# A change to a kernel

A Trainium2 kernel in raw Bass. Each change is traced through the code before it is run; then its result is given, and at the end why.

## The inputs

From the reference program:

~~~python
D_MODEL = 1024
BATCH = 1
SEQ = 256
DEPTH = 2
MEM_LEN = 256
HEAD_DIM = 64
LRU_WIDTH = 256
LRU_BLOCKS = 4
LRU_BLOCK = LRU_WIDTH // LRU_BLOCKS
CONV_WIDTH = 4
LRU_C = 8.0
FOX_HEADS = 8
FOX_WIDTH = FOX_HEADS * HEAD_DIM
RET_HEADS = 4
RET_WIDTH = RET_HEADS * HEAD_DIM
MIX_WIDTH = LRU_WIDTH + FOX_WIDTH + RET_WIDTH
SPLIT_SIZES = (LRU_WIDTH, LRU_WIDTH, FOX_WIDTH, FOX_WIDTH, FOX_WIDTH, FOX_HEADS, RET_WIDTH, RET_WIDTH, RET_WIDTH, RET_WIDTH)
IN_WIDTH = sum(SPLIT_SIZES)
CROSS_HEADS = 4
CROSS_HEAD_DIM = D_MODEL // CROSS_HEADS
D_FF = ((8 * D_MODEL + 3 * 256 - 1) // (3 * 256)) * 256
Q_BLOCK = 128
RET_CHUNK = 128
ROPE_THETA = 10000.0
EPS = 1e-6
DEPTH_2 = 1
D_MIX = D_MODEL
N_HEADS = 8
N_KV_HEADS = 2
D_ATTN = N_HEADS * HEAD_DIM
D_KV = N_KV_HEADS * HEAD_DIM
WINDOW = 128
BLOCK = 128
D_GMLP = D_MIX - D_ATTN
CHUNK = 128
N_GMLP_GROUPS = 8
GMLP_GROUP_DIM = D_GMLP // N_GMLP_GROUPS
D_IN = D_ATTN + 2 * D_KV + 2 * D_GMLP
N_EXPERTS = 16
CAPACITY_FACTOR = 2
def setup_inputs(seed=0):
    out = dict(first_inputs(seed))
    for name, value in second_inputs(seed + 1).items():
        if name != "x":
            out[name + "_2"] = value
    return out
def setup_inputs(seed=0):
    import zlib
    import numpy as np
    out = dict(_drawn_inputs(seed))
    spreads = {}
    factors = {'b_rg': 8.0,
     'b_ig': 8.0,
     'post_ffn_g': 3.208,
     'b_ada_2': 6.329,
     'norm_pre_mix_2': 3.564,
     'norm_post_mix_2': 4.075,
     'sink_2': 64.0,
     'sgu_ln_g_2': 21.609,
     'sgu_ln_b_2': 200.0,
     'b_s_2': 5.673,
     'norm_out_attn_2': 5.071,
     'norm_out_gmlp_2': 5.338,
     'norm_post_ffn_2': 4.462}
    for name, (base, spread) in spreads.items():
        noise = np.random.default_rng([zlib.crc32(name.encode()), seed]).standard_normal(out[name].shape)
        drawn = base * np.exp(spread * noise) if base else spread * noise
        out[name] = __import__('jax').numpy.asarray(drawn.astype(out[name].dtype))
    for name, factor in factors.items():
        out[name] = (out[name] * factor).astype(out[name].dtype)
    return out
~~~

## The kernel

This version passes the check below. Parts that the changes do not touch are left out, as marked.

~~~python
from contextlib import ExitStack
import math
import numpy as np
import concourse.bass as bass
from concourse import mybir
F32 = mybir.dt.float32
I32 = mybir.dt.int32
F32R = mybir.dt.float32r
ALU = mybir.AluOpType
ACT = mybir.ActivationFunctionType
AX = mybir.AxisListType
EPS = 1e-6
# ... lines 13 to 26 left out
C_ONES, C_FREQ, C_IOTA, C_MASK, C_DEC, C_DIST = 128, 256, 288, 320, 576, 2112
NCONST = 2624
# ... lines 29 to 36 left out
        own = np.where(diff >= 0, np.exp(gamma[h] * np.maximum(diff, 0)), 0.0) / 8
# ... lines 38 to 49 left out
class Signals:
# ... lines 51 to 56 left out
    def up(self, family, *key, by=1):
        n = self.count[family] = self.count.get(family, 0) + by
        assert ((family, *key) not in self.value) if self.first else self.value[(family, *key)] == (family, n), (family, key)
        self.value[(family, *key)] = (family, n)
        return self.sem(family), by
    def step(self, family):
        self.count[family] = self.count.get(family, 0) + 1
        return self.sem(family), 1
# ... lines 65 to 68 left out
    def at(self, *name):
        family, n = self.value.get(name, (name[0], 1)) if self.first else self.value[name]
        return self.sem(family), n
# ... lines 72 to 76 left out
class Banks:
# ... lines 78 to 82 left out
    def take(self, name, hold):
        i = self.next % 4
        while i in self.held.values():
            i = (i + 1) % 4
        self.next = i + 1
        self.n[i] += 1
        self.uses[name] = (i, self.n[i])
        if hold:
            self.held[name] = i
        return i, self.n[i]
# ... lines 93 to 116 left out
    def step(self, n=1):
        for _ in range(n):
            for jobs in self.lanes:
                if jobs:
                    try:
                        next(jobs[0])
                    except StopIteration:
                        jobs.pop(0)
# ... lines 125 to 127 left out
GROUPS = ((0,), (1,), (2, 4, 6), (3, 5, 7))
# ... lines 129 to 141 left out
def memory(nc, ctx):
    M = Memory()
    def sb(name, shape, dt=F32, at=ctx):
        return at.enter_context(nc.sbuf_tensor(name, shape, dt))
    M.PS = ctx.enter_context(nc.psum_tensor("PS", [128, 8, 512], F32))
    with ExitStack() as dense:
        CN1 = sb("CN1", [128, NCONST + 512 + 3584 + 4096], F32, dense)
    sb("below", [128, NCONST + 4096 + 2048])
    M.SEL = sb("SEL", [128, 2, 512])
    sb("above", [128, 1024])
    C1, N1 = CN1[:, 0:NCONST + 4096], CN1[:, NCONST + 4096:NCONST + 8192]
    M.CST, M.AD = C1[:, 0:NCONST], [C1[:, NCONST + 256 * i:NCONST + 256 + 256 * i] for i in range(2)]
    J1 = C1[:, NCONST + 512:NCONST + 512 + 3584]
    M.ID = M.CST[:, 0:128]
    M.XN, M.GA = (N1[:, 2048 * i:2048 * i + 2048].rearrange("p (a b) -> p a b", a=2) for i in range(2))
    M.PP = [J1[:, 512 * i:512 + 512 * i] for i in range(3)]
    M.PQ = [J1[:, 1536 + 512 * i:2048 + 512 * i] for i in range(2)]
    M.JK = J1[:, 2560:3584]
    M.DG, M.D2, M.D3 = (M.JK[:, 256 * i:256 * i + 256] for i in range(1, 4))
    M.TEMP = [M.JK[:, 256 * i:256 * i + 256] for i in range(4)]
    M.SQ = M.JK[:, 256:768]
    M.PT = sb("PT", [128, PC["n"]])
    M.X = sb("X", [128, 2, 1024])
    M.WR = sb("WR", [128, 8, 16])
    M.T = sb("T", [128, 288])
    M.CSN = sb("CSN", [128, 4, 32])
    M.WF = sb("WF", [128, 8, 8])
    M.ONE = sb("ONE", [128, 8], F32R)
    M.FH, M.FL = (sb(n, [128, 64], F32R)[:, 0:64].rearrange("p (a b) -> p a b", a=8) for n in ("FH", "FL"))
    with ExitStack() as first:
        M.S = sb("S", [128, 10240], F32, first)
        M.BD = sb("BD", [128, 4, 128], F32, first)
        M.MEM = [sb(n, [128, 8, 256], F32R, first) for n in ("MEMh", "MEMl")]
        M.HT = [sb(n, [128, 8, 256], F32R, first) for n in ("HTh", "HTl")]
        M.W = sb("W", [128, 2048 * NW], F32, first)
        M.SLOT = [M.W[:, 2048 * i:2048 * i + 2048] for i in range(NW)]
        M.SLOT = M.SLOT[-1:] + M.SLOT[:-1]
        M.WH = [sb(f"WH{i}", [128, 2048], F32R, first) for i in (1, 0)][::-1]
        M.WL = [sb(f"WL{i}", [128, 2048], F32R, first) for i in range(2)]
        M.MX = [sb(n, [128, 8, 256], F32R, first) for n in ("MXh", "MXl")]
    M.XS = sb("XS", [128, 8, 512])
    sb("hidden", [128, 4096])
    HALF = sb("HALF", [128, BIG // 2])
    WB = sb("WB", [128, BIG * 5])
    BD = M.BD[:, :, :].rearrange("p a b -> p (a b)")
    M.WRG, M.FOLD, M.LC, M.LP = BD[:, 0:144], BD[:, 144:160], M.WF[:, :, :].rearrange("p a b -> p (a b)")[:, 0:16], M.DG
# ... lines 188 to 193 stand in the diff
    M.BIG = [WB[:, BIG * i:BIG * i + BIG] for i in range(5)]
    M.BIG.insert(1, C1[:, 320:320 + BIG])
    M.BIG.append(M.S[:, 0:BIG])
    M.HALVES = [CN1[:, 320 + BIG:320 + BIG + BIG // 2], HALF[:, :]]
# ... lines 198 to 202 left out
    M.GB = view(9216, 1024)
    M.XN1 = view(7168, 2, 1024)
    M.QT, M.KT, M.V = view(0, 4, 256), view(1024, 4, 256), view(2048, 2, 512)
    M.XC, M.LY = view(3072, 2, 256), view(3584, 2, 256)
    M.A1, M.A2, M.A3, M.A4 = (view(4096 + 512 * i, 2, 256) for i in range(4))
    M.LX = view(5120, 2, 259)
    M.RQ, M.RK, M.RV, M.RG = (view(6144 + 512 * i, 2, 256) for i in range(4))
    M.QR, M.KR, M.S1 = view(8192, 2, 256), view(8704, 2, 256), view(9216, 2, 256)
    M.R1, M.R2 = (v.rearrange("p (t h f) -> p t h f", t=2, h=4) for v in (M.DG, M.D2))
    M.ZF = [v[0:8, :] for v in (M.DG, M.D2, M.D3, M.JK[:, 0:256])]
    M.CN = M.MX[0][0:72, 6, :]
    M.ANG = M.S[:, 9728:9792].rearrange("p (t f) -> p t f", t=2)
    M.TURNS = M.S[:, 9792:9856].rearrange("p (t f) -> p t f", t=2)
    M.REST = M.S[:, 9856:9984].rearrange("p (s t f) -> p s t f", s=2, t=2)
    M.CQ, M.TMP = view(0, 8, 256), view(0, 2, 1024)
    M.TMP2, M.XS0 = view(8192, 2, 1024), view(7680, 8, 32)
    M.CV, M.CK = M.XN, N1[:, 2048:4096].rearrange("p (a b) -> p a b", a=8)
    M.A = [view(512 * i, 2, 256) for i in range(2)]
    M.AK = view(2048, 8, 128)
    M.AS = [M.AK[:, :, 32 * i:32 * i + 32] for i in range(4)]
    M.AW = [view(3072 + 2048 * i, 8, 256) for i in range(2)]
    M.K2, M.V2 = view(1024, 2, 256), view(1536, 2, 128)
    M.VG, M.UG = view(1792, 2, 512), view(2816, 2, 512)
    M.G1, M.G2 = view(3840, 2, 512), view(4864, 2, 512)
    M.WS, M.LN = view(5888, 8, 128), view(6912, 2, 512)
    M.AT, M.GM = view(7936, 2, 512), view(8960, 2, 512)
    M.HD = [view(4096 + 704 * i, 704) for i in range(2)]
    M.HH = [view(5504 + 704 * i, 22, 32) for i in range(2)]
    M.SG = [view(6912 + 256 * i, 256) for i in range(2)]
    M.R4 = view(7424, 2, 128)
    M.DN = [view(8192 + 1024 * i, 2, 512) for i in range(2)]
    M.small, at = {}, 0
    for name, n in (("mhalf", 1), ("warm", 1), ("zero", 1), ("ss4", 4), ("ms", 2), ("rs", 2), ("rs2", 2), ("spl", 4),
                    ("sp1", 4), ("sp2", 4), ("sp3", 4), ("sp4", 4), ("sp5", 4), ("hb", 8), ("cs", 8), ("MT", 32),
                    ("gs", 16), ("bf", 2), ("snk", 8), ("nmx", 16), ("mxx", 16), ("sms", 16), ("rcp", 16), ("esk", 16),
                    ("st6", 12), ("mv", 4), ("s80", 8), ("s81", 8), ("s82", 8), ("s83", 8), ("s84", 8), ("posf", 2),
                    ("aff", 32), ("amx", 2), ("asm", 2)):
        M.small[name] = M.T[:, at:at + n]
        if name == "nmx":
            M.small["affs"] = M.T[:, at:at + 32]
        at += n
    return M
def tensor_program(e, C):
    up, at, same, M = C.sig.up, C.sig.at, C.sig.same, C.M
    PS, HT, MX, MEM, X, S = M.PS, M.HT, M.MX, M.MEM, M.X, M.S
    beside = Beside()
    C.units.begin()
    C.banks.begin()
    def take(name, hold=False):
        i, k = C.banks.take(name, hold)
        if k > 1:
            e.wait_ge(C.sig.sem(f"bank{i}"), k - 1)
        return PS[:, 4 + i, :]
    def free(*use):
        return C.free(use)
    def drop(name):
        C.banks.held.pop(name)
    def mm(o, l, r, start, stop):
        return e.matmul(o, l, r, start=start, stop=stop, skip_group_check=True)
    def mm3(o, l, r, start, stop):
        mm(o, l[0], r[0], start, False)
# ... lines 264 to 273 left out
        ps = two(take(to, hold=True))
# ... lines 275 to 287 left out
        ps = two(take(to, hold=True))
# ... lines 289 to 317 left out
    def turning(name, srcs, chunks):
        for k0 in range(0, chunks, 2):
            ps = two(take(("turn", name, k0)))
            for k in range(2):
                for t in range(2):
                    o, i = ps[:, k, 128 * t:128 * t + 128], srcs[t][:, 128 * (k0 + k):128 * (k0 + k) + 128]
                    ins = e.transpose(o, i, M.ID)
            ins.then_inc(*up("full", "turn", name, k0))
            yield
    def norming(name, rows=M.XN1, pad=0):
        for _ in range(1 + pad):
            yield
        e.wait_ge(*at("scaled_first", name, 1))
        e.wait_ge(*at("scaled_second", name, 1))
        yield from turning(name, [rows[:, 0, :], rows[:, 1, :]], 8)
    def busy(name, n):
        use = ("busy", *name)
        ps = take(use)
        for _ in range(n):
            ins = mm(ps[:, 0:256], M.ID, M.CST[:, 0:256], True, True)
        ins.then_inc(*C.freed(*use))
    def turn_tile(name, t):
        e.wait_ge(*at("scaled_first", name, t))
        e.wait_ge(*at("scaled_second", name, t))
        for b in range(4):
            ps = two(PS[:, b, :])
            for k in (b, b + 4):
                ins = e.transpose(ps[:, k // 4, 128 * t:128 * t + 128], M.XN1[:, t, 128 * k:128 * k + 128], M.ID)
# ... lines 346 to 379 left out
        ps, acc, ones = take(("ada", n)), products(i, M), M.CST[:, C_ONES:C_ONES + 128]
# ... lines 381 to 389 left out
    def mixer(l):
# ... lines 391 to 483 left out
        def ret_s(c):
            ps = [take(("rs", l, h)) for h in (2 * c, 2 * c + 1)]
            if c == 0:
                e.wait_ge(*free("turn", ("tq", l), 0))
                e.wait_ge(*free("turn", ("tk", l), 0))
            for i, po in enumerate((0, 64)):
                mm(ps[i][:, 0:256], M.KR[po:po + 64, c, 0:128], M.QR[po:po + 64, c, :], True, True)
            for i, po in enumerate((0, 64)):
                mm(ps[i][:, 256:384], M.KR[po:po + 64, c, 128:256], M.QR[po:po + 64, c, 128:256], True, True).then_inc(
                    *up("full", "rs", l, 2 * c + i))
        def ret_v(h):
            P = M.PP[(12 * l + 8 + h) % 3]
            e.wait_ge(*free("rs", l, h))
# ... lines 497 to 502 left out
            mm(o1, P[:, 256:384], v1, False, True).then_inc(*up("ret", l, h))
# ... lines 504 to 523 left out
        if l == 0:
            beside.finish(memory)
            e.wait_ge(*free("turn", ("mem",), 6))
# ... lines 527 to 558 left out
        e.wait_ge(*free("turn", ("ret", l), 0))
# ... lines 560 to 642 left out
    def second():
# ... lines 644 to 673 left out
        def turned(h):
            P = M.PP[h % 3]
            e.wait_ge(*(at("pt_out", "second", h - 1) if h else at("yfree", "ffn", 1, 1, 0)))
            e.wait_ge(*at("exp", "second", h))
# ... lines 678 to 707 left out
        beside.add(heads)
        proj_t("w_in_2", 0, 1, HT, ("q2", 1))
        for j, (name, n) in enumerate((("v", 0), ("v", 1), ("u", 0), ("u", 1))):
# ... lines 711 to 717 stand in the diff
            e.wait_ge(*at("vn", t))
            for g in range(8):
                ins = mm(ps[:, 64 * g:64 * g + 64], M.WS[:, g, :], M.VG[:, t, 64 * g:64 * g + 64], True, True)
            ins.then_inc(*up("full", "sgu", t))
            beside.step()
        beside.finish(heads)
        ps = take(("lc",))
        e.wait_ge(*at("wr"))
        e.wait_ge(*at("gs"))
# ... lines 727 to 746 stand in the diff
        out_unit("w_out_2", 0, 0, y)
        out_unit("w_out_2", 0, 1, y, last=True)
    second()
    e.wait_ge(*at("cst"))
    def turn_x(t):
        e.wait_ge(*at("x", "mix2", t, 1))
        for a in range(2):
            ps = take(("x_t", t, a))
            for k in range(4):
                ins = e.transpose(ps[:, 128 * k:128 * k + 128], X[:, t, :].rearrange("p (q k) -> p k q", k=8)[:, 4 * a + k, :], M.ID)
            ins.then_inc(*up("full", "x_t", t, a))
    def logit_parts(t):
        ps = take(("lgp", t))
        e.wait_ge(*at("wrg"))
        for k in range(8):
# ... lines 762 to 764 left out
            ins = mm(ps[g:g + 32, 0:128], M.WRG[:, 16 * k:16 * k + 32], M.HF[:, k, 128 * t:128 * t + 128], k < 4, k >= 4)
        ins.then_inc(*up("full", "lgp", t))
    turn_x(0)
    busy(("exp", 0), 2)
# ... lines 769 to 771 left out
    ps = take(("lg",))
    for t in range(2):
        e.wait_ge(*free("lgp", t))
        ins = mm(ps[:, 16 * t:16 * t + 16], M.LP[:, 128 * t:128 * t + 128], M.FOLD, True, True)
    ins.then_inc(*up("full", "lg"))
    aff = M.small["aff"]
    busy(("exp", 2), 3)
    ps = take(("aff_t",))
    e.wait_ge(*at("aff"))
# ... lines 781 to 810 stand in the diff
        i = place(C.loads)
        e.wait_ge(*at(f"b{i}", C.loads))
        C.loads += 1
# ... lines 814 to 829 left out
        ps = spare(("sg", ex))
# ... lines 831 to 834 left out
    def scatter(ex, hf):
        e.wait_ge(*at(f"dn{hf}", ex))
        e.wait_ge(*free("sg", ex))
        for t in range(2):
            ps = spare(("scat", ex, hf, t))
            mm(ps, M.SG[ex % 2][:, 128 * t:128 * t + 128], M.DN[ex % 2][:, hf, :], True, True).then_inc(
# ... lines 841 to 846 left out
    def scatter_last(ex):
        e.wait_ge(*free("sg", ex))
        for t in range(2):
            for hf in range(2):
                if t == 0:
                    e.wait_ge(*at(f"dn{hf}", ex))
                mm(PS[:, 2 * t + hf, :], M.SG[ex % 2][:, 128 * t:128 * t + 128], M.DN[ex % 2][:, hf, :], False, True).then_inc(
# ... lines 854 to 890 left out
    for ex in range(16):
        for m in range(2):
# ... lines 893 to 895 left out
            for k in range(8):
# ... lines 897 to 902 left out
                if (ex, m) == (1, 0):
                    e.wait_ge(*free("xs", k))
# ... lines 905 to 936 left out
def scalar_program(e, C):
    up, at, M, K = C.sig.up, C.sig.at, C.M, C.M.small
    PS, HT, MX, MEM, X = M.PS, M.HT, M.MX, M.MEM, M.X
    beside = Beside()
    step, now, free, freed = C.sig.step, C.sig.now, C.free, C.freed
# ... lines 942 to 968 left out
    def full(*use):
        e.wait_ge(*at("full", *use))
        i, _ = C.banks.uses[use]
        return PS[:, 4 + i, :]
# ... lines 973 to 978 left out
    def scaled(name, src=X, dst=M.XN1):
        for t in range(2):
            e.wait_ge(*at("rstd", name, t))
            e.activation(dst[:, t, 512:1024], src[:, t, 512:1024], ACT.Copy, scale=K["rs"][:, t:t + 1]).then_inc(
# ... lines 983 to 1178 left out
        ps = two(full("rg", l))
        e.wait_ge(*at("rot", l, 0, 1))
        e.activation(M.S1, ps, ACT.Tanh, scale=0.5).then_inc(*up("rg_tanh", l))
# ... lines 1182 to 1282 left out
    def second():
# ... lines 1284 to 1313 left out
        def step(i, between=None, *args):
            if 2 <= i < 10:
                turned(i - 2)
            if between:
                between(*args)
            if i < 8:
                scores(i)
# ... lines 1321 to 1330 left out
        def gelu_tanh(name, n):
            _, t1, t2 = gelu_views(name, n)
            e.wait_ge(*at("gelu_poly", name, n))
# ... lines 1334 to 1337 left out
        ps = full("kv2")
# ... lines 1339 to 1353 left out
        def half_scaled(name, src, rs):
            e.wait_ge(*at("rstd", name, 0))
            e.activation(src[:, 0, :], src[:, 0, :], ACT.Copy, scale=rs[:, 0:1]).then_inc(*up("scaled_second", name, 0))
# ... lines 1357 to 1370 left out
    squares(("exp",), X, ("x", "mix2"), (0,))
# ... lines 1372 to 1374 left out
    squares(("exp",), X, ("x", "mix2"), (1,))
# ... lines 1376 to 1379 left out
        ins = e.activation(o, o, ACT.Exp, bias=K["amx"][:, t:t + 1], accum_out=K["asm"][:, t:t + 1])
    ins.then_inc(*up("aexp"))
    def xs_out(k, o, i):
# ... lines 1383 to 1390 stand in the diff
            e.wait_ge(*at("turned", ex - 2))
        e.wait_ge(*at("gu", ex, 0))
        for hf in range(2):
            e.activation(M.HD[ex % 2][:, 352 * hf:352 * hf + 352], PS[:, hf, 0:352], ACT.Tanh, scale=0.5).then_inc(
                *up("h_tanh", ex, hf))
        if ex == 0:
            for k in range(0, 8, 2):
                xs_out(k, M.XS[:, k, 32:512], full("xs", k)[:, 32:512]).then_inc(*freed("xs", k))
        ps = full("sg", ex)
# ... lines 1400 to 1405 left out
def vector_program(e, C):
    up, at, M, K = C.sig.up, C.sig.at, C.M, C.M.small
    PS, HT, MX, MEM, X = M.PS, M.HT, M.MX, M.MEM, M.X
    beside = Beside()
    now, free, freed, same = C.sig.now, C.free, C.freed, C.sig.same
# ... lines 1411 to 1416 left out
    def step():
        return C.sig.step("dve_step")
    def own():
        e.wait_ge(*now("dve_step"))
    def ts(o, i, s1, s2, o1, o2=None):
        return e.tensor_scalar(o, i, s1, None, o1) if o2 is None else e.tensor_scalar(o, i, s1, s2, o1, o2)
    def stt(o, a, s, b, o1, o2):
        return e.scalar_tensor_tensor(out=o, in0=a, scalar=s, in1=b, op0=o1, op1=o2)
    def low(m):
        i = m % 2
        e.wait_ge(*at("high", m))
        e.tensor_tensor(M.WL[i][:, :], M.SLOT[m % NW], M.WH[i][:, :].bitcast(F32),
                        ALU.subtract).then_inc(*up("low", m))
        done.add(m)
    def low_half(m, p):
        i, c = m % 2, slice(1024 * p, 1024 * p + 1024)
        e.wait_ge(*at("high", m))
        e.tensor_tensor(M.WL[i][:, c], M.SLOT[m % NW][:, c], M.WH[i][:, c].bitcast(F32),
                        ALU.subtract).then_inc(*(up("low", m) if p else up("low", m, "half")))
# ... lines 1436 to 1456 left out
    def full(*use):
        e.wait_ge(*at("full", *use))
        i, _ = C.banks.uses[use]
        return PS[:, 4 + i, :]
    def mean_square(name, ready, t, out):
        e.wait_ge(*ready)
        stt(K["ms"][:, t:t + 1], K["ss4"][:, 2 * t:2 * t + 1], EPS, K["ss4"][:, 2 * t + 1:2 * t + 2], ALU.add, ALU.add).then_inc(
            *up(out, *name, t))
    def norm_head(name, src=X, dst=M.XN1, together=False, between=None):
# ... lines 1466 to 1470 left out
        for t in range(2):
# ... lines 1472 to 1474 left out
            ts(dst[:, t, 0:512], src[:, t, 0:512], K["rs"][:, t:t + 1], None, ALU.mult).then_inc(*up("scaled_first", name, t))
    def normed(name, gain):
        for k in range(8):
            e.wait_ge(*at("hi", name, k))
            stt(HT[1][:, k, :], two(PS[:, k % 4, :])[:, k // 4, :], gain[:, k:k + 1], HT[0][:, k, :].bitcast(F32), ALU.mult, ALU.subtract).then_inc(
                *up("lo", name, k))
    def turning(name, dst, first, chunks, gain):
        for k0 in range(0, chunks, 2):
# ... lines 1483 to 1487 left out
            ins.then_inc(*freed("turn", name, k0))
# ... lines 1489 to 1501 left out
    def post_norm(y, gain, src=None, tmp=M.TMP, between=None, before_sum=None):
        for t in range(2):
# ... lines 1504 to 1517 left out
            for h in range(2):
                c = slice(512 * h, 512 * h + 512)
                e.wait_ge(*at("yfree", *y, t, h))
                stt(X[:, t, c], tmp[:, t, c], K["rs2"][:, t:t + 1], X[:, t, c], ALU.mult, ALU.add).then_inc(*up("x", *y, t, h))
    def modulation(i):
# ... lines 1523 to 1531 left out
        for k in range(1, 8):
# ... lines 1533 to 1535 left out
            stt(acc, w[:, k], K["cs"][:, k:k + 1], acc, ALU.mult, ALU.add).then_inc(*(up("ada_acc", ADA[i]) if k == 7 else step()))
        yield
    def ada_sum(i):
# ... lines 1539 to 1543 left out
        ps, sec, j = PS[:, 4 + i, :], n // 4, n % 4
# ... lines 1545 to 1554 left out
        stt(o, i, 1.0 if sec in (1, 4) else 0.0, b, ALU.add, ALU.add).then_inc(*freed("ada", n))
# ... lines 1556 to 1606 left out
    def rotary():
# ... lines 1608 to 1613 left out
        turn = 2 * np.pi
# ... lines 1615 to 1643 left out
    def mixer(l):
# ... lines 1645 to 1727 left out
        ps = two(full("lx", l))
# ... lines 1729 to 1816 left out
        ps = two(full("rg", l))
        e.wait_ge(*at("rg_tanh", l))
        stt(flat(M.RG), flat(M.S1), 1.0, flat(ps), ALU.add, ALU.mult).then_inc(*freed("rg", l))
# ... lines 1820 to 1822 left out
        for w, dst in (("tq", M.QR), ("tk", M.KR)):
# ... lines 1824 to 1826 left out
            ins.then_inc(*freed("turn", (w, l), 0))
# ... lines 1828 to 1843 left out
    def cross(l):
        def scores(h):
            P, col = M.PP[h % 3], 2 * h
            ps = two(full("cs", l, h))
            e.tensor_reduce(K["mxx"][:, col:col + 2], ps, AX.X, ALU.max).then_inc(*step())
# ... lines 1849 to 1857 left out
        def values(h):
            ps = two(full("co", l, h))
            e.wait_ge(*at("co_high", l, h))
            e.tensor_tensor(MX[1][:, 2 * h:2 * h + 2, :], ps, MX[0][:, 2 * h:2 * h + 2, :].bitcast(F32), ALU.subtract).then_inc(
# ... lines 1862 to 1881 left out
    def ffn(l):
        for n in range(11):
# ... lines 1884 to 1892 left out
            stt(flat(A), flat(A), 1.0, g, ALU.add, ALU.mult).then_inc(*freed("g", l, n))
# ... lines 1894 to 1900 left out
            stt(flat(A), flat(A), 0.5, u, ALU.mult, ALU.mult).then_inc(*freed("u", l, n))
            e.wait_ge(*at("f_hi", l, n))
            e.tensor_tensor(MX[1][:, 2 * i:2 * i + 2, :], A, MX[0][:, 2 * i:2 * i + 2, :].bitcast(F32), ALU.subtract).then_inc(
# ... lines 1904 to 1915 left out
        ins = e.tensor_copy(M.ONE[64 * i:64 * i + 64, :], M.ID[0:64, 0:8])
# ... lines 1917 to 1933 left out
    def second():
# ... lines 1935 to 1940 left out
        for k0 in (0, 4):
# ... lines 1942 to 1947 left out
            for k in range(k0, k0 + 4):
                e.wait_ge(*at("hi", ("mix2",), k))
                e.tensor_tensor(HT[1][:, k, :], M.TEMP[k % 4], HT[0][:, k, :].bitcast(F32), ALU.subtract).then_inc(*up("biased_low", k))
        def scores(h):
# ... lines 1952 to 1955 left out
            stt(P, M.CST[:, C_DIST:C_DIST + 512], float(2.0 ** -(h + 1)), PS[:, h % 2, :], ALU.mult, ALU.add).then_inc(*up("sc_out", "second", h))
# ... lines 1957 to 1959 left out
            e.tensor_reduce(K["mxx"][:, col:col + 2], two(P), AX.X, ALU.max).then_inc(*step())
            own()
            ts(K["nmx"][:, col:col + 2], K["mxx"][:, col:col + 2], K["snk"][:, h:h + 1], -1.0, ALU.max, ALU.mult).then_inc(*up("nmx", "second", h))
        def factors(h):
            col = 2 * h
            e.wait_ge(*at("exp", "second", h))
# ... lines 1966 to 1977 left out
        def head_step(i):
            if i < 8:
                scores(i)
            if 1 <= i < 9:
                factors(i - 1)
            if i >= 4 and i % 2 == 0:
                values(i - 4)
                values(i - 3)
# ... lines 1986 to 1988 left out
        def gelu_poly(name, n):
            y, t1, _ = gelu_views(name, n)
            e.wait_ge(*at("gelu_sq", name, n))
            ts(t1, t1, 0.044715, 1.0, ALU.mult, ALU.add).then_inc(*step())
            own()
            e.tensor_tensor(t1, t1, y, ALU.mult).then_inc(*up("gelu_poly", name, n))
        def gelu_out(name, n):
            y, _, t2 = gelu_views(name, n)
            e.wait_ge(*at("gelu_tanh", name, n))
            stt(y, t2, 1.0, y, ALU.add, ALU.mult).then_inc(*up("gelu", name, n))
        def layer_norm_head():
            e.wait_ge(*at("gelu", "v", 1))
            for t in range(2):
                e.bn_stats(K["st6"][:, 6 * t:6 * t + 6], M.VG[:, t, :]).then_inc(*step())
            own()
            for t in range(2):
                ins = e.bn_aggr(K["mv"][:, 2 * t:2 * t + 2], K["st6"][:, 6 * t:6 * t + 6])
            ins.then_inc(*step())
            own()
            ts(K["ms"], K["mv"][:, 1:4:2], 0.25, EPS, ALU.mult, ALU.add).then_inc(*up("ln_ms"))
# ... lines 2009 to 2018 stand in the diff
        e.tensor_tensor(M.GA[:, 0, :], M.GA[:, 0, :], M.GB, ALU.mult).then_inc(*up("ga_mix"))
        ps = full("kv2")
# ... lines 2021 to 2025 left out
        head_step(0)
        head_step(1)
        unit()
        head_step(2)
        head_step(3)
        unit()
        gelu_poly("v", 0)
        gelu_out("v", 0)
        head_step(4)
        head_step(5)
        unit()
        gelu_poly("v", 1)
# ... lines 2038 to 2051 stand in the diff
                            par("b_s", 0, 8).unsqueeze(2).broadcast_to([128, 8, 64]), ALU.add).then_inc(*freed("sgu", t))
        def gated(t):
            o = M.GM[:, t, :]
            e.wait_ge(*free("sgu", t))
            e.wait_ge(*at("gelu", "u", 1))
            stt(o, o, 0.5, M.UG[:, t, :], ALU.mult, ALU.mult).then_inc(*up("gated2", t))
        def half_square(name, src, ss, ms):
            e.tensor_tensor_reduce(M.XN[:, 1, 0:512], src[:, 1, :], src[:, 1, :], 1.0, 0.0, ALU.mult, ALU.add, ss).then_inc(*step())
            own()
            ts(ms[:, 1:2], ss, 1.0 / 512, EPS, ALU.mult, ALU.add).then_inc(*up("ms", name, 1))
        def half_scaled(name, src, rs):
# ... lines 2063 to 2071 stand in the diff
        e.wait_ge(*at("gm_sq"))
        ts(K["ms"][:, 0:1], K["ss4"][:, 0:1], 1.0 / 512, EPS, ALU.mult, ALU.add).then_inc(*up("ms", ("gm",), 0))
        head_step(10)
        e.wait_ge(*at("o2_out", 7))
        half_square(("at",), M.AT, K["ss4"][:, 3:4], K["amx"])
        half_scaled(("gm",), M.GM, K["rs2"])
        e.wait_ge(*at("at_sq"))
        ts(K["amx"][:, 0:1], K["ss4"][:, 1:2], 1.0 / 512, EPS, ALU.mult, ALU.add).then_inc(*up("ms", ("at",), 0))
        half_scaled(("at",), M.AT, K["rs"])
        e.tensor_copy(M.LC, full("lc")[:, 0:16]).then_inc(*freed("lc"))
        run_all(turning(("gm",), MX, 4, 4, par("nog2", 0, 4)))
# ... lines 2083 to 2087 left out
        ts(M.NID, M.ID[0:16, 0:16], -PICKED, None, ALU.mult)
        e.tensor_reduce(M.FOLD, M.ID.rearrange("p (g e) -> p e g", g=4)[:, 0:16, :], AX.X, ALU.add)
        e.tensor_tensor(M.WRG[:, 0:128].rearrange("p (k e) -> p k e", k=8), M.WR[:, :, :],
                        K["gs"][:, 8:16].unsqueeze(2).broadcast_to([128, 8, 16]), ALU.mult).then_inc(*up("wrg"))
# ... lines 2092 to 2106 left out
    for t in range(2):
        e.wait_ge(*at("rstd", ("exp",), t))
        c = slice(16 * t, 16 * t + 16)
        ins = stt(aff[:, c], lg[:, c], K["rs"][:, t:t + 1], M.LC, ALU.mult, ALU.add)
    ins.then_inc(*freed("lg"))
    e.wait_ge(*free("lg"))
    e.tensor_reduce(K["amx"], aff.rearrange("p (t e) -> p t e", t=2), AX.X, ALU.max).then_inc(*step())
# ... lines 2114 to 2119 left out
        ins = ts(K["aff"][:, 16 * t:16 * t + 16], K["aff"][:, 16 * t:16 * t + 16], K["asm"][:, t:t + 1], None, ALU.mult)
    ins.then_inc(*up("aff"))
    wk, m8, msk, pos = M.W1[0:16, 0, :], M.W1[0:16, 1, 0:8], M.W1[0:16, 2, :], M.W1[0:16, 3, :]
    at_ = full("aff_t")[0:16, 0:256]
    for i in range(4):
        src = wk if i else at_
        e.max(m8, src).then_inc(*step())
        own()
        e.match_replace(wk, m8, src, -1.0).then_inc(*(step() if i else freed("aff_t")))
        if i:
# ... lines 2130 to 2151 stand in the diff
    def xs_out(k, o, i):
# ... lines 2153 to 2160 stand in the diff
        for hf in range(2):
            o, g, u = M.HD[e2][:, 352 * hf:352 * hf + 352], PS[:, hf, 0:352], PS[:, 2 + hf, 0:352]
            e.wait_ge(*at("h_tanh", ex, hf))
            stt(o, o, 1.0, g, ALU.add, ALU.mult).then_inc(*up("gate", ex, hf))
            e.wait_ge(*at("gate", ex, hf))
            e.wait_ge(*at("gu", ex, 1))
            stt(o, o, 0.5, u, ALU.mult, ALU.mult).then_inc(*up("hidden", ex, hf))
# ... lines 2168 to 2171 left out
        if ex == 0:
            for k in range(1, 8, 2):
                xs_out(k, M.XS[:, k, 32:512], full("xs", k)[:, 32:512]).then_inc(*freed("xs", k))
# ... lines 2175 to 2190 left out
def gpsimd_program(e, C):
    up, at, M, K, D = C.sig.up, C.sig.at, C.M, C.M.small, C.D
    free = C.free
    def power(o, i, n):
        return e.tensor_tensor(o, i, K["mhalf"] if n == 1 else K["mhalf"].broadcast_to([128, n]), ALU.pow)
    def rstd(name, rs=K["rs"], ms=K["ms"]):
        for t in range(2):
            e.wait_ge(*at("ms", name, t))
            power(rs[:, t:t + 1], ms[:, t:t + 1], 1).then_inc(*up("rstd", name, t))
# ... lines 2200 to 2203 left out
    def gain(row, *to):
        e.dma_start(M.GB, row.broadcast_to([128, 1024])).then_inc(*up("gb", *to, by=16))
# ... lines 2206 to 2209 left out
    for l in range(2):
        rstd(("mix", l))
        e.wait_ge(*at("lo", ("mix", l), 7))
        e.dma_start(M.WF[:, :, :], D["w_in"][l][:, 2048:2056].rearrange("(k p) n -> p k n", p=128)).then_inc(*up("wf", l, by=16))
# ... lines 2214 to 2219 left out
        if l == 0:
            e.dma_start(M.WR[:, :, :], D["w_router_2"][0].rearrange("(p k) n -> p k n", k=8)).then_inc(*up("wr", by=16))
# ... lines 2222 to 2226 left out
        for n, (raw, res) in enumerate(((M.S1, M.RQ), (M.QR, M.RK))):
            x, o = (v.rearrange("p t (h s f) -> p t h s f", h=4, s=2) for v in (raw, res))
            e.wait_ge(*free("rk" if n else "rq", l))
            for s in range(2):
# ... lines 2231 to 2235 left out
                e.tensor_tensor(o[:, :, :, s], M.R1, M.R2, ALU.add if s else ALU.subtract).then_inc(*up("rot", l, n, s))
        e.wait_ge(*at("ret_var", l))
        power(K["s84"], K["s83"], 8).then_inc(*up("ret_rstd", l))
        e.wait_ge(*free("turn", ("ret", l), 0))
# ... lines 2240 to 2248 left out
        if l:
            e.wait_ge(*at("y", "cross", 1))
            for g in range(2):
                e.dma_start(M.GA[:, g, :], D["b_ada_2"][0:1, 2048 + 3072 * g:3072 + 3072 * g].broadcast_to([128, 1024])).then_inc(
                    *up("ga", *((0,) if g == 0 else ()), by=16))
# ... lines 2254 to 2257 left out
    e.wait_ge(*at("biased_low", 7))
    e.dma_start(M.WS, D["w_st"]).then_inc(*up("ws", by=16))
    e.dma_start(M.LN[:, 0, :], D["sgu_ln_g_2"][0:1, :].broadcast_to([128, 512])).then_inc(*up("ln", 0, by=16))
# ... lines 2261 to 2273 stand in the diff
    gain(D["norm_post_ffn_2"][0:1, :], "moe")
    post_rstd(("mix2",))
    rstd(("exp",))
    e.wait_ge(*free("pos_t"))
    for ex in range(16):
        if ex:
            e.wait_ge(*at("full", "sg", ex - 1))
        for t in range(2):
            c = 16 * t + ex
            ins = e.tensor_tensor(M.R4[:, t, :].rearrange("p (q c) -> p q c", q=4),
                                  M.SEL[:, t, 32 * ex:32 * ex + 32].unsqueeze(1).broadcast_to([128, 4, 32]),
                                  K["affs"][:, c:c + 1].unsqueeze(2).broadcast_to([128, 4, 32]), ALU.mult)
        ins.then_inc(*up("r4", ex))
    post_rstd(("moe",))
def sync_program(e, C, out):
    up, at, same, M, K, D = C.sig.up, C.sig.at, C.sig.same, C.M, C.M.small, C.D
    units = C.units.all
    def load_unit(m):
# ... lines 2292 to 2298 left out
        e.dma_start(M.SLOT[m % NW].rearrange("p (a b) -> p a b", a=a),
                    src.rearrange("(k p) n -> p k n", p=128)).then_inc(*up(f"w{m % NW}", m, by=16))
# ... lines 2301 to 2305 left out
    for t in range(2):
        e.dma_start(M.X[:, t, :], D["x"][0, 128 * t:128 * t + 128, :]).then_inc(*up(f"x{t}", by=16))
        for h in range(2):
            same(("x", t, h), (f"x{t}",))
    e.dma_start(M.CST[:, 0:128], D["consts"][:, 0:128]).then_inc(*up("id", by=16))
    load_unit(0)
    e.dma_start(M.PT[:, :], D["params"]).then_inc(*up("par", by=16))
    e.dma_start(K["posf"].bitcast(I32), D["positions_t"]).then_inc(*up("sm", 0, by=16))
    e.dma_start(K["bf"][0:8, :], D["fox_b_t"]).then_inc(*up("sm", 1, by=16))
    e.dma_start(K["snk"], D["sink_2"].broadcast_to([128, 8])).then_inc(*up("sm", by=16))
# ... lines 2316 to 2318 left out
    e.dma_start(M.CST[:, 128:NCONST], D["consts"][:, 128:NCONST]).then_inc(*up("cst", by=16))
    for t in range(2):
        e.dma_start(M.XN[:, t, :], D["mem"][0, 128 * t:128 * t + 128, :]).then_inc(*up(f"mem{t}", by=16))
        for h in range(2):
            same(("mem", t, h), (f"mem{t}",))
    for what, i in C.units.order[NW - 1:]:
# ... lines 2325 to 2354 left out
    for ex in range(16):
        for wname in ("w_gate_2", "w_up_2", "w_down_2"):
            w = D[wname][0, ex].rearrange("(p r) d -> p (r d)", p=128)
            for i in range(4):
                if c == EXTRA:
                    e.wait_ge(*at("full", "lg"))
                    e.wait_ge(*at("sq", ("exp",), 1, 1))
                    e.wait_ge(*at("ga_moe"))
                    for h in range(2):
                        lo = BIG * i + BIG // 2 * h
                        e.dma_start(M.HALVES[h], w[:, lo:lo + BIG // 2]).then_inc(*up(f"half{h}", by=16))
# ... lines 2366 to 2368 left out
                if (ex, wname, i) == (15, "w_down_2", 3):
                    for j, piece in enumerate(PIECES):
                        lo, hi = 512 * piece[0], 512 * piece[-1] + 512
                        e.dma_start(buf[:, lo:hi], w[:, BIG * i + lo:BIG * i + hi]).then_inc(*up(f"piece{j}", 0, by=16))
                    continue
                e.dma_start(buf, w[:, BIG * i:BIG * i + BIG]).then_inc(*up(sem, key, by=16))
    for t in range(2):
        for h in range(2):
            e.wait_ge(*at("x", "moe", t, h))
            e.dma_start(out[0, 128 * t:128 * t + 128, 512 * h:512 * h + 512], M.X[:, t, 512 * h:512 * h + 512]).then_inc(
# ... lines 2379 to 2382 left out
        self.M, self.D, self.sig = M, D, sig
        self.banks, self.units = Banks(), Units()
    def free(self, *use):
        use = use[0] if len(use) == 1 and isinstance(use[0], tuple) else use
        i, k = self.banks.uses[use]
        return self.sig.sem(f"bank{i}"), k
    def freed(self, *use):
        i, _ = self.banks.uses[use]
        return self.sig.sem(f"bank{i}"), 1
# ... lines 2392 to 2455 left out
~~~

## The check

Each version is built for the chip and then run in the instruction-level simulator with its race detector on. The run must end, and the outputs must be finite and agree with the reference within bounds. A version can fail by a data race, a semaphore race, a deadlock, NaN or inf, wrong values, a read of memory that it has not written, or a refusal by the build. The simulator fills memory that was never written with NaN and refuses most reads of bytes that still belong to an earlier tile.

## Change 1, to the kernel above

~~~diff
--- before.py
+++ after.py
@@ -188,6 +188,7 @@
     M.HF = N1[:, 0:2048].rearrange("p (a b) -> p a b", a=8)
     M.YA = N1[:, 0:2048].rearrange("p (a b) -> p a b", a=2)
     M.W1 = N1[:, 2048:3072].rearrange("p (a b) -> p a b", a=4)
+    M.SEL0, M.WIDE = ([C1[:, C_ONES + 32 * t:C_ONES + 32 * t + n] for t in range(2)] for n in (32, 128))
     M.NID = M.CSN[0:16, 0, 0:16]
     M.PLACE = [(11008 + BIG * i, 11008 + BIG * i + BIG) for i in range(5)]
     M.PLACE.insert(1, None)
@@ -711,7 +712,7 @@
             proj_r("w_in_2", 0, (5, 6, 3, 4)[j], HT, (name + "g", n))
         for t in range(2):
             if t == 0:
-                busy(("sgu",), 7)
+                busy(("sgu",), 5)
             ps = take(("sgu", t))
             if t == 0:
                 e.wait_ge(*at("ws"))
@@ -727,20 +728,20 @@
         for k in range(8):
             ins = mm(ps[:, 0:16], M.small["MT"][:, 16 + k:17 + k].broadcast_to([128, 128]), M.WR[:, k, :], k == 0, k == 7)
         ins.then_inc(*up("full", "lc"))
-        busy(("gm", 0), 6)
+        busy(("gm", 0), 3)
         e.wait_ge(*at("scaled_first", ("gm",), 1))
         e.wait_ge(*at("scaled_second", ("gm",), 0))
         for _ in turning(("gm",), [M.GM[:, 0, :], M.GM[:, 1, :]], 4):
             pass
-        busy(("gm", 1), 3)
+        busy(("gm", 1), 2)
         y = ("mix2",)
         e.wait_ge(*free("turn", ("gm",), 0))
-        e.wait_ge(*free("turn", ("gm",), 2))
         out_unit("w_out_2", 0, 2, y, of=("heads2",), start=True)
         e.wait_ge(*at("scaled_first", ("at",), 1))
         e.wait_ge(*at("scaled_second", ("at",), 0))
         for _ in turning(("at",), [M.AT[:, 0, :], M.AT[:, 1, :]], 4):
             pass
+        e.wait_ge(*free("turn", ("gm",), 2))
         out_unit("w_out_2", 0, 3, y)
         e.wait_ge(*free("turn", ("at",), 0))
         e.wait_ge(*free("turn", ("at",), 2))
@@ -781,30 +782,30 @@
     for t in range(2):
         ins = e.transpose(ps[0:16, 128 * t:128 * t + 128], aff[:, 16 * t:16 * t + 16], M.ID)
     ins.then_inc(*up("full", "aff_t"))
-    busy(("exp", 3), 11)
+    busy(("exp", 3), 12)
     ps = take(("pos_t",))
-    e.wait_ge(*at("pos"))
-    for t in range(2):
-        for j, by in ((3, M.ID[0:16, 0:16]), (2, M.NID)):
-            ins = mm(ps[:, 16 * t:16 * t + 16], M.W1[0:16, j, 128 * t:128 * t + 128], by, j == 3, j == 2)
+    for j, by, what in ((2, M.NID, "picked"), (3, M.ID[0:16, 0:16], "pos")):
+        e.wait_ge(*at(what))
+        for t in range(2):
+            ins = mm(ps[:, 16 * t:16 * t + 16], M.W1[0:16, j, 128 * t:128 * t + 128], by, j == 2, j == 3)
     ins.then_inc(*up("full", "pos_t"))
     busy(("exp", 4), 2)
-    def picked(ps, k, a, b):
+    def picked(ps, k, by):
         for t in range(2):
-            ins = mm(ps, X[:, t, :].rearrange("p (q k) -> p k q", k=8)[:, k, :], M.SEL[:, t, a:b], t == 0, t == 1)
+            ins = mm(ps, X[:, t, :].rearrange("p (q k) -> p k q", k=8)[:, k, :], by[t], t == 0, t == 1)
         return ins
     def gather_first(i):
         ps = take(("xs0", i))
         if i == 0:
             e.wait_ge(*at("sel0"))
-        for k in GROUPS[i]:
-            ins = picked(ps[:, 32 * k:32 * k + 32], k, 0, 32)
+        for j, k in enumerate(GROUPS[i]):
+            ins = picked(ps[:, 128 * j:128 * j + 128], k, M.WIDE)
         ins.then_inc(*up("full", "xs0", i))
     def gather(k):
         ps = take(("xs", k))
         if k == 0:
             e.wait_ge(*free("pos_t"))
-        picked(ps[:, 32:512], k, 32, 512).then_inc(*up("full", "xs", k))
+        picked(ps[:, 32:512], k, [M.SEL[:, t, 32:512] for t in range(2)]).then_inc(*up("full", "xs", k))
     C.loads = 0
     rest = 0
     def chunk():
@@ -1383,8 +1384,8 @@
         return e.activation(o, i, ACT.Identity, scale=K["gs"][:, 8 + k:9 + k], bias=K["MT"][:, 16 + k:17 + k])
     for i in (0, 2):
         ps = full("xs0", i)
-        for k in GROUPS[i]:
-            ins = xs_out(k, M.XS0[:, k, :], ps[:, 32 * k:32 * k + 32])
+        for j, k in enumerate(GROUPS[i]):
+            ins = xs_out(k, M.XS0[:, k, :], ps[:, 128 * j:128 * j + 32])
         ins.then_inc(*freed("xs0", i))
     for ex in range(16):
         if ex >= 2:
@@ -2009,10 +2010,14 @@
         def layer_norm():
             e.wait_ge(*at("ln_rs"))
             ts(K["rs"], K["rs"], 0.5, None, ALU.mult).then_inc(*step())
-            own()
+            e.wait_ge(*at("ln"))
             for t in range(2):
                 v = M.VG[:, t, :]
-                ts(v, v, K["mv"][:, 2 * t:2 * t + 1], K["rs"][:, t:t + 1], ALU.subtract, ALU.mult).then_inc(*up("ln_c", t))
+                stt(v, v, K["mv"][:, 2 * t:2 * t + 1], M.LN[:, 0, :], ALU.subtract, ALU.mult).then_inc(*step())
+            for t in range(2):
+                v = M.VG[:, t, :]
+                own()
+                stt(v, v, K["rs"][:, t:t + 1], M.LN[:, 1, :], ALU.mult, ALU.add).then_inc(*up("vn", t))
         unit()
         unit()
         e.wait_ge(*at("gb", "mix2"))
@@ -2038,14 +2043,12 @@
         gelu_out("v", 1)
         layer_norm_head()
         head_step(6)
+        layer_norm()
         head_step(7)
         unit()
         gelu_poly("u", 0)
-        layer_norm()
         gelu_out("u", 0)
         head_step(8)
-        gelu_poly("u", 1)
-        head_step(9)
         def spatial(t):
             ps = full("sgu", t)
             e.tensor_tensor(M.GM[:, t, :].rearrange("p (g c) -> p g c", g=8), ps.rearrange("p (g c) -> p g c", g=8),
@@ -2063,9 +2066,10 @@
             e.wait_ge(*at("rstd", name, 1))
             ts(src[:, 1, :], src[:, 1, :], rs[:, 1:2], None, ALU.mult).then_inc(*up("scaled_first", name, 1))
         spatial(0)
+        gelu_poly("u", 1)
+        spatial(1)
         gelu_out("u", 1)
         gated(0)
-        spatial(1)
         gated(1)
         e.wait_ge(*at("gated2", 1))
         half_square(("gm",), M.GM, K["ss4"][:, 2:3], K["ms"])
@@ -2130,22 +2134,22 @@
             own()
         else:
             e.wait_ge(*free("aff_t"))
-    ts(msk, wk, 0.0, None, ALU.is_lt).then_inc(*step())
-    own()
+    ts(msk, wk, 0.0, None, ALU.is_lt).then_inc(*up("picked"))
+    e.wait_ge(*at("picked"))
     e.tensor_tensor_scan(pos, msk, K["zero"][0:16, :].broadcast_to([16, 256]), 0.0, ALU.add, ALU.add).then_inc(*up("pos"))
     ps, iota = full("pos_t"), M.CST[:, C_IOTA:C_IOTA + 32]
     for t in range(2):
-        ins = ts(M.SEL[:, t, 0:32], iota, ps[:, 16 * t:16 * t + 1], K["rs"][:, t:t + 1], ALU.is_equal, ALU.mult)
+        ins = ts(M.SEL0[t], iota, ps[:, 16 * t:16 * t + 1], K["rs"][:, t:t + 1], ALU.is_equal, ALU.mult)
     ins.then_inc(*up("sel0"))
     for t in range(2):
-        sel = M.SEL[:, t, 32:512].rearrange("p (e c) -> p e c", e=15)
-        ins = e.tensor_tensor(sel, ps[:, 16 * t + 1:16 * t + 16].unsqueeze(2).broadcast_to([128, 15, 32]),
-                              iota.unsqueeze(1).broadcast_to([128, 15, 32]), ALU.is_equal)
+        sel = M.SEL[:, t, :].rearrange("p (e c) -> p e c", e=16)
+        ins = e.tensor_tensor(sel, ps[:, 16 * t:16 * t + 16].unsqueeze(2).broadcast_to([128, 16, 32]),
+                              iota.unsqueeze(1).broadcast_to([128, 16, 32]), ALU.is_equal)
     ins.then_inc(*step())
     e.reciprocal(K["amx"], K["rs"]).then_inc(*step())
     own()
     for t in range(2):
-        ts(M.SEL[:, t, 32:512], M.SEL[:, t, 32:512], K["rs"][:, t:t + 1], None, ALU.mult)
+        ts(M.SEL[:, t, :], M.SEL[:, t, :], K["rs"][:, t:t + 1], None, ALU.mult)
     for t in range(2):
         ins = ts(K["affs"][:, 16 * t:16 * t + 16], aff[:, 16 * t:16 * t + 16], K["amx"][:, t:t + 1], None, ALU.mult)
     ins.then_inc(*freed("pos_t"))
@@ -2153,8 +2157,8 @@
         return ts(o, i, K["gs"][:, 8 + k:9 + k], K["MT"][:, 16 + k:17 + k], ALU.mult, ALU.add)
     for i in (1, 3):
         ps = full("xs0", i)
-        for k in GROUPS[i]:
-            ins = xs_out(k, M.XS0[:, k, :], ps[:, 32 * k:32 * k + 32])
+        for j, k in enumerate(GROUPS[i]):
+            ins = xs_out(k, M.XS0[:, k, :], ps[:, 128 * j:128 * j + 32])
         ins.then_inc(*freed("xs0", i))
     for ex in range(16):
         e2 = ex % 2
@@ -2261,13 +2265,6 @@
     e.dma_start(M.LN[:, 1, :], D["sgu_ln_b_2"][0:1, :].broadcast_to([128, 512])).then_inc(*up("ln", by=16))
     e.wait_ge(*at("ln_ms"))
     power(K["rs"], K["ms"], 2).then_inc(*up("ln_rs"))
-    e.wait_ge(*at("ln"))
-    for t in range(2):
-        v = M.VG[:, t, :]
-        e.wait_ge(*at("ln_c", t))
-        e.tensor_tensor(v, v, M.LN[:, 0, :], ALU.mult).then_inc(*up("ln_g", t))
-        e.wait_ge(*at("ln_g", t))
-        e.tensor_tensor(v, v, M.LN[:, 1, :], ALU.add).then_inc(*up("vn", t))
     rstd(("gm",), K["rs2"])
     rstd(("at",), K["rs"], K["amx"])
     e.wait_ge(*at("full", "turn", ("gm",), 2))
~~~

### Trace

1. The diff, in order.
 - memory: new views `M.SEL0` (32 wide) and `M.WIDE` (128 wide) on `C1` from column `C_ONES + 32 * t`.
 - tensor, sgu: `busy` goes from 7 to 5.
 - tensor, gm: `busy` goes 6 to 3 and 3 to 2; `free("turn", ("gm",), 2)` moves after the `at` transposes.
 - tensor, routing: `busy(("exp", 3))` goes 11 to 12; the `pos_t` matmuls are reordered, with a new signal `picked`; `picked()` takes a list `by`; `gather_first` writes 128-column blocks.
 - scalar: xs0 is read at `128 * j`.
 - vector: `layer_norm` takes over the gain and bias and moves earlier; `head_step(9)` goes; `spatial(1)` and `gelu_poly("u", 1)` move.
 - vector, routing: `picked` replaces a step; `SEL0` is written first, then all of `SEL`; xs0 offsets change.
 - gpsimd: the LN multiply and add go, with the waits on `ln`, `ln_c` and `ln_g`.

2. Columns of the new views. `C_ONES` is 128 and `C_FREQ` 256. SEL0[0] is 128:160 and SEL0[1] is 160:192. WIDE[0] is 128:256 and WIDE[1] is 160:288. All lie in `M.CST`, which is loaded by `e.dma_start(M.CST[:, 128:NCONST], ...)`, so no byte is unwritten. `M.BIG[1]` and `M.HALVES[0]` begin at 320, above both views, and iota at 288:320 is untouched. WIDE[0] also contains SEL0[1] and leftover ones; those feed only output columns 32 and up of each 128-wide block, and the readers take `128 * j:128 * j + 32`. The wide reads need `sel0`, which the second `ts` increments, so both tiles are covered. Three blocks of 128 make 384 columns, within one bank of 512. This closes on the arithmetic.

3. Who else reads columns 128:192 near the time SEL0 is written? `ones` in the ada sums belongs to the earlier modulation. `busy` is another reader: `ins = mm(ps[:, 0:256], M.ID, M.CST[:, 0:256], True, True)`. Its moving operand is columns 0:256, which contains 128:192. Is any `busy` unordered with the write?
 - `busy(("exp", 3), 12)` stands before the `pos_t` matmuls on the tensor queue. The Trainium skill's page on TensorE states that MATMULs start and complete in program order, so the increment of `full pos_t` follows these reads.
 - `busy(("exp", 4), 2)` stands directly after `ins.then_inc(*up("full", "pos_t"))`. Its two matmuls are issued after that increment's matmul.

4. The other side. Vector runs `full("pos_t")`, whose body is `e.wait_ge(*at("full", *use))`, and then `ts(M.SEL0[t], iota, ps[...], K["rs"][...], ALU.is_equal, ALU.mult)`. No wait stands between them. It therefore starts once the fourth pos_t matmul completes. The busy matmuls signal only through `C.freed(*use)` on their own bank semaphore, and vector waits on no such value before writing. In the other direction, the tensor engine waits for `sel0` only in `gather_first(0)`, later than the busy.

5. Could `take` inside `busy(("exp", 4))` hold it in an ordered place? Taking no held banks here, the rotation runs lg at i, exp 2 at i+1, aff_t at i+2, exp 3 at i+3, pos_t at i, exp 4 at i+1. Its predecessor on bank i+1 is exp 2, freed by the tensor engine itself. No wait on vector arises there, and a wait would only delay the reads further into the writes. With t = 0, vector writes 128:160 while the first busy matmul streams 0:256; with t = 1 it writes 160:192. The busy product is never used, but the read of those SBUF bytes is a real access. Before the change the write went to `M.SEL[:, t, 0:32]`, a separate tensor. So this is an unordered read and write of SBUF, met during the run.

6. The `pos_t` accumulation order. Old order per t: j=3 start, j=2 stop, each group closed before the next began. New trips: (j=2,t=0,start), (j=2,t=1,start), (j=3,t=0), (j=3,t=1). Outputs are `ps[:, 0:16]` and `ps[:, 16:32]` of one bank, each over 128 partitions. Does the second start harm the first group? The Trainium skill's PSUM page says a `first_mm` matmul clears the written bits over the whole 2 KiB bank on the quadrants it writes, and that two groups open in one bank × quadrant cannot both use it. So (j=2,t=1) clears the bits of columns 0:16, and (j=3,t=0) overwrites instead of adding. The `-PICKED` share is lost for t=0, whose matches against iota then come out wrong. These are finite wrong values, visible only when outputs are compared.

7. The `picked` signal. `up("picked")` follows the `msk` write, and the wait precedes the j=2 matmul. `M.NID` was written earlier on vector by an instruction with no increment, on the same engine as the later `picked`; many waited instructions separate them. `pos` follows by its own signal. Nothing new breaks here.

8. `layer_norm`. `at("ln")` resolves to the second DMA's value, 32, since `("ln", 0)` took 16; both LN rows have landed. `rs` is halved with a step, the two centring `stt` add steps, and `own()` precedes each second pass, so rs and v are settled. `vn` is raised by vector per t, and tensor waits for it. Operands are SBUF tensors with a `[P, 1]` scalar, legal for VectorE. gpsimd raises `ln_rs` after `ln_ms`, which `layer_norm_head` gives earlier, so the earlier call makes no cycle.

9. `head_step(9)`: `9 < 8` is false, `1 <= 9 < 9` is false, and 9 is odd, so the printed branches do nothing. `spatial(0)` and `spatial(1)` need `full sgu`, which depends on vn from vector, already raised. `gated(1)` still follows `gelu_out("u", 1)`.

10. The moved gm wait. `turning(("gm",), MX, 4, 4, ...)` gives chunks in pairs, k0 = 0 then k0 = 2. `out_unit` 2 now waits only for k0 = 0, and unit 3 waits for k0 = 2 before it. The body of `out_unit` is left out; the pairing of units with chunks is consistent with the waits shown.

11. Full SEL. Both `tensor_tensor` calls write all 16 experts, with a step and `own()` before the scaling, and `freed("pos_t")` comes at the end. `gather(0)` waits for that. It closes on the wait.

12. Weighing. Two faults stand. The pos_t group loses its first term on every schedule, but shows as wrong numbers only at the end. The unordered read of `M.CST[:, 0:256]` by `busy(("exp", 4), 2)` against the writes of `M.SEL0` is also present on every schedule and is met during the run by the race detector. The forecast is a data race first, with wrong values behind it.

Verdict before the run: it fails with a data race (chance of passing: 3 in 100).

### Result

The version failed with a data race.

~~~text
RaceCondition: Single-core race (core 0)
WRITE(CN1) without proper synchronization with prior op READ(CN1) which is PE instruction #6523, but this WRITE is only synchronized with PE instructions through #6521.
Prior Instruction I-7279 :  PE Matmult out=[dt.float32@PS_set+2048:[[4096, 128], [1, 256]]] in=[dt.float32@CN1_set:[[10816, 128], [1, 256]], dt.float32@CN1_set:[[10816, 128], [1, 128]]] start_tensor_calc=True stop_tensor_calc=True tile_size=(128, 128) tile_position=(0, 0)  update:S[s_bank0]++1
Current Instruction I-14236 : DVE TensorScalarPtr wait:S[s_full]>=64 out=[dt.float32@CN1_set+128:[[10816, 128], [1, 32]]] in=[dt.float32@CN1_set+288:[[10816, 128], [1, 32]], dt.float32@PS_set+3584:[[4096, 128], [1, 1]], dt.float32@T_set+9:[[288, 128], [1, 1]]] op0=AluOpType.is_equal reverse0=False op1=AluOpType.mult reverse1=False apply_transpose=False is_tensor_scalar_addr=False is_scalar_tensor_tensor=False is_tensor_tensor_scan=False negate_second_output=False 
~~~

## Trying a fix

Steps 3 to 5 found it: PE #6523 is the second matmul of `busy(("exp", 4), 2)`, past #6521, which `s_full` >= 64 covers; the DVE writes CN1+128. That filler must read only `M.ID`. Step 6's interleaved `pos_t` groups are mended too, by finishing each `t` in turn.

~~~diff
--- before.py
+++ after.py
@@ -332,9 +332,9 @@
         e.wait_ge(*at("scaled_second", name, 1))
         yield from turning(name, [rows[:, 0, :], rows[:, 1, :]], 8)
-    def busy(name, n):
+    def busy(name, n, width=256):
         use = ("busy", *name)
         ps = take(use)
         for _ in range(n):
-            ins = mm(ps[:, 0:256], M.ID, M.CST[:, 0:256], True, True)
+            ins = mm(ps[:, 0:width], M.ID, M.CST[:, 0:width], True, True)
         ins.then_inc(*C.freed(*use))
     def turn_tile(name, t):
@@ -785,10 +785,10 @@
     busy(("exp", 3), 12)
     ps = take(("pos_t",))
-    for j, by, what in ((2, M.NID, "picked"), (3, M.ID[0:16, 0:16], "pos")):
-        e.wait_ge(*at(what))
-        for t in range(2):
+    for t in range(2):
+        for j, by, what in ((2, M.NID, "picked"), (3, M.ID[0:16, 0:16], "pos")):
+            e.wait_ge(*at(what))
             ins = mm(ps[:, 16 * t:16 * t + 16], M.W1[0:16, j, 128 * t:128 * t + 128], by, j == 2, j == 3)
     ins.then_inc(*up("full", "pos_t"))
-    busy(("exp", 4), 2)
+    busy(("exp", 4), 4, 128)
     def picked(ps, k, by):
         for t in range(2):
~~~

The last filler now streams columns 0:128, while `SEL0` occupies 128:192, so the accesses are disjoint; four matmuls stream as many columns as two did. Bank rotation and increments stay. Each `pos_t` group finishes before the next start, while the first `picked` product still precedes `pos`. The main risk is another unordered access or a stall in the moved normalisation and `gelu` work, partly behind left-out lines; success is more likely. Chance of passing: 84 in 100.

The patched version passed the check.

The run confirms the patched version in the simulator; it was not run on a chip. The filler's reads and the `SEL0` writes no longer share bytes, so the race is cured without a new wait. No run tested the regrouped `pos_t` matmuls alone. Regrouping gives up part of the change: the `picked` product for t=1 is now issued behind the wait on `pos`. Giving each `t` its own bank would keep both early.

## Why change 1 failed

A write must be synchronized with every earlier read of the same bytes by another engine, as the message demands for this pair; a wait on one matmul's increment does not cover matmuls issued after it. Before the change these values went to the separate tensor `M.SEL`, which no `busy` reads. For this pair only the checker objects. By the code the busy product is never read, and the bank's next user waits for `freed`, so changed operand bytes reach no result.

The trace in hindsight. Steps 3 to 5 decided the race and hold. One detail of step 2 is false: `M.HALVES[0]` begins at `320 + BIG`, not at 320. It still lies above both views, so that step's conclusion holds. Step 10 rested on the left-out body of `out_unit`, and step 9 spoke only for printed branches.

Step 6's second fault, where the start for t=1 clears the written bits of the open t=0 group, was never shown by a run: the race stopped the failing version first, and the patched version closes each group before the next starts. The Trainium skill's PSUM page supports the step.

To carry over. When a new view is laid over a shared constant tile, list every reader of the enclosing columns, throwaway filler matmuls included. Check that each read of the written bytes is ordered either before the write or after it; the writer's wait does not order reads issued after the signal it waits on.
